# Modulated transformer block with Fourier mixing, windowed attention and gated feed-forward

A Trainium2 kernel in Tile, and a series of changes to it. Each change is traced through the code, then its result is given.

Weight units stream in on `nc.sync` into four `raw` slots; `split_unit` turns each into a high part (ScalarE) and a remainder (VectorE) in the three-slot tags `wh` and `wl`, and TensorE multiplies the parts against split activations such as `hH` and `hL`. Each `next_unit` call splits one unit unless `late` is set, ticks the `Paced` side generators, issues one more `raw` load and pops one unit from `ready`. Before and during the first projection, `mod_cols` loads `wm` tiles on the same `nc.sync` queue, multiplies them by `csz` into the single `md` PSUM slot and writes the modulation columns `msc[0]` and `msh[0]`, which `modulate` applies to the normalised input. Later phases run Fourier mixing and attention beside the gate projection, then the output projection and the feed-forward. Tile derives every semaphore from reads and writes of tiles, and under `tc.manual_schedule()` each queue keeps the order in which the code is written.

## The inputs

The reference program's inputs, by name, type and shape:

~~~text
x_prompt: float32 [1, 128, 2048]
x_sample: float32 [1, 256, 2048]
cache_k: float32 [1, 1, 128, 16, 64]
cache_v: float32 [1, 1, 128, 16, 64]
c: float32 [1, 2048]
c_ctx: float32 [2048]
w_mod: float32 [1, 2048, 12288]
b_mod: float32 [1, 12288]
norm1_g: float32 [1, 2048]
norm2_g: float32 [1, 2048]
w_in: float32 [1, 2048, 4096]
q_norm_g: float32 [1, 64]
k_norm_g: float32 [1, 64]
rpb: float32 [1, 16, 15, 31]
w_na_proj: float32 [1, 1024, 2048]
w_fnet_proj: float32 [1, 1024, 2048]
w_gate: float32 [1, 2048, 4096]
w_o: float32 [1, 2048, 2048]
w_gate_up: float32 [1, 2048, 11264]
w_down: float32 [1, 5632, 2048]
~~~

## The kernel

This version passes the check below. Parts that the changes do not touch are left out, as marked.

~~~python
import functools
import itertools
from collections import deque
from contextlib import ExitStack
import numpy as np
import concourse.bass as bass
import concourse.tile as tile
from concourse import mybir
from concourse._compat import with_exitstack
from concourse.masks import make_identity
F32 = mybir.dt.float32
F32R = mybir.dt.float32r
AF = mybir.ActivationFunctionType
ALU = mybir.AluOpType
AX = mybir.AxisListType
P = 128
D = 2048
KT = D // P
NH = 16
HD = 64
DNA = 1024
DFN = 1024
DFF = 5632
CTX = 128
LAT = 256
TOK = CTX + LAT
NT = TOK // P
EPS = 1e-6
CH = 512
FG = 256
NL, NC = LAT // 2 + 1, CTX // 2 + 1
HALF = NL + NC
MODS = [(0, 1), (1, 2), (3, 4), (7, 4), (11, 4), (15, 1)]
GROUPS = MODS[:3] + [(7, 9)]
ORDER = [6, 7, 0, 1, 2, 3, 4, 5]
DUE = [0, -0.5, 0, 0]
PREP = [1.3, 1.8, 2.3, 2.3]
PAIR = "qk,b,pv,s0 m0,e0 i0,,s1 m1,e1 i1,,t0,v,,t1,,"
RATES = [1.455, 0.5, 1.1, 0.937, 0.452]
FF_PARTS = [8, 8, 8, 8, 8, 4]
def fr(ap):
    return ap.bitcast(F32)
class Paced:
    def __init__(self, gen, rate=1.0, wait=0):
        self.gen, self.rate, self.due, self.live = gen, rate, -wait * rate, True
        self.then = None
    def step(self):
        if self.live and next(self.gen, self) is self:
            self.live = False
            if self.then:
                self.then()
    def tick(self):
        self.due += self.rate
        while self.due > 0.999:
            self.due -= 1.0
            self.step()
    def drain(self):
        while self.live:
            self.step()
class Ahead:
    def __init__(self, load, items, depth):
        self.load, self.items, self.got = load, iter(items), deque()
        for _ in range(depth):
            self.more()
    def more(self):
        for item in self.items:
            self.got.append((item, self.load(*item)))
            break
    def take(self):
        return self.got.popleft()
@with_exitstack
def trunk_kernel(ctx: ExitStack, tc: tile.TileContext, io: dict):
    nc = tc.nc
    PSUM = bass.MemoryType.PSUM
    DRAM = bass.MemoryType.DRAM
# ... lines 76 to 86 left out
    cache_k = io["cache_k"][0, 0].rearrange("l h d -> l (h d)")
    cache_v = io["cache_v"][0, 0].rearrange("l h d -> l (h d)")
    new_k = io["new_k"][0, 0].rearrange("l h d -> l (h d)")
    new_v = io["new_v"][0, 0].rearrange("l h d -> l (h d)")
    yp = io["y_prompt"][0]
    ys = io["y_sample"][0]
    ctx.enter_context(nc.allow_non_contiguous_dma(reason="small gains and the Toeplitz view of rpb"))
    ctx.enter_context(tc.manual_schedule())
    consts = ctx.enter_context(tc.tile_pool(name="consts", bufs=1))
    hpool = ctx.enter_context(tc.tile_pool(name="hpool", bufs=1))
    wpool = ctx.enter_context(tc.tile_pool(name="wpool", bufs=3))
    small = ctx.enter_context(tc.tile_pool(name="small", bufs=4))
    dram = ctx.enter_context(tc.tile_pool(name="dram", bufs=1, space=DRAM))
    small.tile([P, 56], F32, tag="pad", bufs=1, name="pad")
    ids = iter(range(10**9))
    def nm(s):
        return f"{s}{next(ids)}"
    def split(H, L, x):
        nc.scalar.copy(H, x)
        nc.vector.tensor_sub(L, x, fr(H))
    def mm3(out, aH, aL, bH, bL, start, stop):
        nc.tensor.matmul(out, aH, bH, start=start, stop=False)
        nc.tensor.matmul(out, aH, bL, start=False, stop=False)
        nc.tensor.matmul(out, aL, bH, start=False, stop=stop)
    def warm_sqrt():
        warm = small.tile([P, 1], F32, tag="warm", bufs=1, name=nm("warm"))
        nc.scalar.activation(out=warm, in_=ones[:, 0:1], func=AF.Sqrt)
    def inv_sqrt(out, ssq, n, shape):
        v = small.tile(shape, F32, tag="rs_v", name=nm("rsv"))
        s = small.tile(shape, F32, tag="rs_s", name=nm("rss"))
        t = small.tile(shape, F32, tag="rs_t", name=nm("rst"))
        nc.vector.tensor_scalar(v, ssq, 1.0 / n, EPS, op0=ALU.mult, op1=ALU.add)
        yield
        nc.scalar.activation(out=s, in_=v, func=AF.Sqrt)
        yield
        nc.vector.reciprocal(s, s)
        nc.vector.scalar_tensor_tensor(out=t, in0=s, scalar=-0.5, in1=s, op0=ALU.mult, op1=ALU.mult)
        nc.vector.tensor_mul(t, t, v)
        nc.vector.scalar_tensor_tensor(out=out, in0=t, scalar=1.5, in1=s, op0=ALU.add, op1=ALU.mult)
    units = []
    for k0, n in GROUPS:
        units += [(w_in, u, ci * CH, min(k0 + n - u, 2)) for ci in ORDER for u in range(k0, k0 + n, 2)]
    units += [(w_gate, u, c * CH) for c in range(8) for u in range(0, KT, 2)]
# ... lines 130 to 138 left out
    def load_unit(w2, r0, c0, n=2):
        raw = wpool.tile([P, 2, CH], F32, tag="raw", bufs=4, name=nm("wraw"))
        nc.sync.dma_start(
            raw[:, :n], w2[r0 * P : (r0 + n) * P, c0 : c0 + CH].rearrange("(k p) n -> p k n", p=P)
        )
        return raw[:, :n]
    ready = deque()
    front, behind = [], []
    def split_unit():
        if loads.got:
            _, raw = loads.take()
            H = wpool.tile([P, 2, CH], F32R, tag="wh", name=nm("wh"))
            L = wpool.tile([P, 2, CH], F32R, tag="wl", name=nm("wl"))
            n = raw.shape[1]
            split(H[:, :n], L[:, :n], raw)
            ready.append((H, L))
    def mid_unit():
        for p in front:
            p.tick()
    def next_unit(late=False):
        for p in front:
            p.tick()
        if not late:
            split_unit()
        for p in front + behind:
            p.tick()
        loads.more()
        return ready.popleft()
    ident = consts.tile([P, P], F32, tag="ident", name="ident")
    make_identity(nc, ident)
    ones = consts.tile([P, 32], F32, tag="ones", name="ones")
    nc.vector.memset(ones, 1.0)
    csz = consts.tile([P, KT, 32], F32, tag="csz", name="csz")
    nc.vector.memset(csz, 0.0)
    qg8 = consts.tile([P, 1], F32, tag="qg8", name="qg8")
    rq = consts.tile([P, NT, NH], F32, tag="rq", name="rq")
    hH = [None] * KT
    hL = [None] * KT
    def new_h(kt):
        hH[kt] = hpool.tile([P, TOK], F32R, tag=f"tH{kt}", name=nm(f"hH{kt}_"))
        hL[kt] = hpool.tile([P, TOK], F32R, tag=f"tL{kt}", name=nm(f"hL{kt}_"))
        return hH[kt], hL[kt]
    s_qkvu = [dram.tile([P, NT, CH], F32, tag=f"sq{i}", name=f"s_qkvu{i}") for i in range(8)]
    s_gate = [dram.tile([P, 4, TOK], F32, tag=f"sg{i}", name=f"s_gate{i}") for i in range(8)]
    s_row = {
        ty: [dram.tile([1, D], F32, tag=f"row{ty}{c}", name=f"s_row{ty}{c}") for c in range(2)] for ty in (2, 3, 4, 5)
    }
    s_rpb = dram.tile([7, NH, 64, P], F32, tag="rpb", name="s_rpb")
    def expand_rpb():
        for i in range(7):
            src = bass.AP(io["rpb"].tensor, (4 + i) * 31 + 15 - 63, [[465, NH], [0, 64], [1, P]])
            nc.sync.dma_start(s_rpb[i], src)
            yield
    ng = consts.tile([P, 2, KT], F32, tag="ng", name="ng")
    bcol = consts.tile([P, 2 * KT], F32, tag="bcol", name="bcol")
    msc = [consts.tile([P, KT, 2], F32, tag=f"msc{i}", name=f"msc{i}") for i in range(2)]
    msh = [consts.tile([P, KT, 2], F32, tag=f"msh{i}", name=f"msh{i}") for i in range(2)]
# ... lines 196 to 199 left out
    with ExitStack() as ph:
        ps = ph.enter_context(tc.tile_pool(name="ps", bufs=4, space=PSUM))
        pa = ph.enter_context(tc.tile_pool(name="pa", bufs=3, space=PSUM))
        pmd = ph.enter_context(tc.tile_pool(name="pmd", bufs=1, space=PSUM))
        def mm_tile():
            return ps.tile([P, CH], F32, tag="mm", name=nm("mm"))
        def at_tile():
            return pa.tile([P, CH], F32, tag="at", name=nm("at"))
        ring = itertools.cycle([mm_tile] * 4 + [at_tile] * 3)
        def acc_tile():
            return next(ring)()
        def md_tile():
            return pmd.tile([P, CH], F32, tag="md", name=nm("md"))
        def mod_rows(ty):
            def load(cc, k):
                wm = rpool.tile([P, 2, CH], F32, tag="wm", bufs=3, name=nm("wmr"))
                c0 = ty * D + cc * 2 * CH
                nc.sync.dma_start(
                    wm, w_mod[k * P : (k + 1) * P, c0 : c0 + 2 * CH].rearrange("p (i n) -> p i n", i=2)
                )
                return wm
            src = Ahead(load, [(cc, k) for cc in range(2) for k in range(KT)], 3)
            yield
            for cc in range(2):
                acc = rpool.tile([P, 2, 2, CH], F32, tag="acc", name=nm("accr"))
                row = rpool.tile([P, CH], F32, tag="row", name=nm("row"))
# ... lines 226 to 231 left out
                for k in range(KT):
                    _, wm = src.take()
                    for cnd in range(2):
                        if cnd:
# ... lines 236 to 239 left out
                        else:
                            nc.vector.scalar_tensor_tensor(
                                out=acc[:, cnd], in0=wm, scalar=sc, in1=acc[:, cnd], op0=ALU.mult, op1=ALU.add
                            )
                    src.more()
                    yield
                yield
# ... lines 247 to 261 left out
        def columns(ty):
            r = rpool.tile([32, P], F32, tag="colr", name=nm("colr"))
# ... lines 264 to 281 left out
        def mod_cols(groups, alloc, depth, cols):
            def load(kt0, n, k0):
                w = n * P
                nk = cols // w
                wm = alloc([P, 2, nk, w], "wm")
                for ty in range(2):
                    col = ty * D + kt0 * P
                    nc.sync.dma_start(
                        wm[:, ty],
                        w_mod[k0 * P : (k0 + nk) * P, col : col + w].rearrange("(k p) n -> p k n", p=P),
                    )
                return wm
            items = [(kt0, n, k0) for kt0, n in groups for k0 in range(0, KT, cols // (n * P))]
            src = Ahead(load, items, depth - 1)
            yield
            src.more()
            yield
            for kt0, n in groups:
                if kt0 == 1:
                    src.more()
                w = n * P
                nk = cols // w
                pm = md_tile()
                for k0 in range(0, KT, nk):
                    _, wm = src.take()
                    for kk in range(0, nk, 2):
                        for ty in range(2):
                            for par in range(2):
                                k = k0 + kk + par
                                q = 32 * (2 * ty + par)
                                nc.tensor.matmul(
                                    pm[q : q + 32, :w], csz[:, k, :], wm[:, ty, kk + par, :],
                                    start=k < 2, stop=k >= KT - 2, tile_position=(0, q), skip_group_check=True,
                                )
                    src.more()
                    if k0 + nk < KT:
                        yield
                rows = alloc([P, w], "mrow")
                nc.scalar.copy(rows, pm[:, :w])
                yield
                yield
                pt = md_tile()
                for j in range(n):
                    nc.tensor.matmul(
                        pt[:, j * 4 : j * 4 + 4], rows[:, j * P : (j + 1) * P], sel, start=True, stop=True
                    )
                m = pt[:, : n * 4].rearrange("p (k i c) -> p k i c", i=2, c=2)
                yield
                def bc(ap):
                    return ap.unsqueeze(2).to_broadcast([P, n, 2])
                nc.vector.tensor_add(msh[0][:, kt0 : kt0 + n, :], m[:, :, 0], bc(bcol[:, kt0 : kt0 + n]))
                d = msc[0][:, kt0 : kt0 + n, :]
                nc.vector.tensor_add(d, m[:, :, 1], bc(bcol[:, KT + kt0 : KT + kt0 + n]))
                nc.vector.scalar_tensor_tensor(
                    out=d, in0=d, scalar=1.0, in1=bc(ng[:, 0, kt0 : kt0 + n]), op0=ALU.add, op1=ALU.mult
                )
                yield
        with ExitStack() as pha:
            wmp = phm.enter_context(tc.tile_pool(name="wmp", bufs=3, side="right"))
            cpool = pha.enter_context(tc.tile_pool(name="cpool", bufs=12))
            tmp = pha.enter_context(tc.tile_pool(name="tmpa", bufs=2))
            def c6(shape, name):
                return cpool.tile(shape, F32, tag="c6", name=nm(name))
            def wme(shape, name):
                return wmp.tile(shape, F32, tag=name, bufs=3 if name == "wm" else 1, name=nm(name))
            rows_c = tmp.tile([32, P], F32, tag="rows_c", bufs=1, name="rows_c")
            nc.scalar.dma_start(rows_c[0:16], io["c_ctx"].rearrange("(k p) -> k p", p=P))
            nc.scalar.dma_start(rows_c[16:32], io["c"][0].rearrange("(k p) -> k p", p=P))
            xc = []
            for cc in range(4):
                t = c6([P, NT, CH], "xc")
                nc.sync.dma_start(
                    t[:, 1:3, :], xs[:, cc * CH : (cc + 1) * CH].rearrange("(t p) d -> p t d", p=P)
                )
                nc.sync.dma_start(t[:, 0, :], xp[:, cc * CH : (cc + 1) * CH])
                xc.append(t)
            mods = mod_cols(MODS, wme, 2, 1024)
            next(mods)
            loads = Ahead(load_unit, units, 1)
            next(mods)
            for _ in range(3):
                loads.more()
            rows_n = tmp.tile([64, P], F32, tag="rows_n", bufs=1, name="rows_n")
            nc.gpsimd.dma_start(rows_n[0:16], io["norm1_g"][0].rearrange("(k p) -> k p", p=P))
            nc.gpsimd.dma_start(rows_n[16:32], io["norm2_g"][0].rearrange("(k p) -> k p", p=P))
            nc.gpsimd.dma_start(rows_n[32:64], b_mod[0 : 2 * D].rearrange("(k p) -> k p", p=P))
            sel = consts.tile([P, 4], F32, tag="sel", name="sel")
            nc.gpsimd.dma_start(sel, io["selector"])
            qg = consts.tile([P, 2], F32, tag="qg", name="qg")
            for j in range(2):
                nc.gpsimd.dma_start(qg[j * HD : (j + 1) * HD, 0:1], io["q_norm_g"].rearrange("o d -> d o"))
                nc.gpsimd.dma_start(qg[j * HD : (j + 1) * HD, 1:2], io["k_norm_g"].rearrange("o d -> d o"))
            kg_row = consts.tile([P, HD], F32, tag="kg_row", name="kg_row")
            nc.gpsimd.dma_start(kg_row, io["k_norm_g"][0].partition_broadcast(P))
            wmask = consts.tile([P, HD], F32, tag="wmask", name="wmask")
            nc.gpsimd.dma_start(wmask, io["winmask"])
            pt = at_tile()
            nc.tensor.transpose(pt[:, 0:32], rows_c, ident[:32, :32])
            nc.scalar.activation(
                out=csz[:, :, 0:2], in_=pt[:, 0:32].rearrange("p (c k) -> p k c", c=2), func=AF.Silu
            )
            warm_sqrt()
            ssx = small.tile([P, NT, 4], F32, tag="ssx", bufs=1, name="ssx")
            xT = []
            for cc in range(4):
                xT.append(c6([P, 4, TOK], "xT"))
                for k in range(4):
                    o = acc_tile()
                    for t in (1, 2, 0):
                        nc.tensor.transpose(o[:, t * P : (t + 1) * P], xc[cc][:, t, k * P : (k + 1) * P], ident)
                    nc.vector.tensor_copy(xT[cc][:, k], o[:, :TOK])
                for t in (1, 2, 0):
                    junk = tmp.tile([P, CH], F32, tag="junk", bufs=1, name=nm("junk"))
                    nc.scalar.activation(
                        out=junk, in_=xc[cc][:, t], func=AF.Square, accum_out=ssx[:, t, cc : cc + 1]
                    )
                if cc == 1:
                    pt = at_tile()
                    nc.tensor.transpose(pt[:, 0:64], rows_n, ident[:64, :64])
                    nc.vector.tensor_copy(ng, pt[:, 0:32].rearrange("p (i k) -> p i k", i=2))
                    nc.vector.tensor_copy(bcol, pt[:, 32:64])
                    nc.vector.tensor_scalar_mul(qg8, qg[:, 0:1], HD**-0.5)
            ss1 = small.tile([P, NT], F32, tag="ss1", bufs=1, name="ss1")
            nc.vector.tensor_reduce(out=ss1, in_=ssx, axis=AX.X, op=ALU.add)
            r1 = small.tile([P, NT], F32, tag="r1", bufs=1, name="r1")
            for _ in inv_sqrt(r1, ss1, D, [P, NT]):
                pass
            o = at_tile()
            for t in range(NT):
                nc.tensor.transpose(o[:, t * P : (t + 1) * P], r1[:, t : t + 1].to_broadcast([P, P]), ident)
            rB = tmp.tile([P, TOK], F32, tag="rB", bufs=1, name="rB1")
            nc.scalar.copy(rB, o[:, :TOK])
            scaled = [0]
            def scale():
                for kt in range(KT):
                    v = xT[kt // 4][:, kt % 4]
                    nc.vector.tensor_mul(v, v, rB)
                    scaled[0] = kt + 1
                    yield
# ... lines 421 to 423 left out
            def modulate(kt):
                while scaled[0] <= kt:
                    scales.step()
                v = xT[kt // 4][:, kt % 4]
                H, L = new_h(kt)
                f = tmp.tile([P, TOK], F32, tag="hf", name=nm("hf"))
# ... lines 430 to 432 left out
                ]
                if kt == 0:
                    for sl, sc, sh in conds:
                        nc.vector.tensor_scalar(f[:, sl], v[:, sl], sc, sh, op0=ALU.mult, op1=ALU.add)
                        nc.scalar.copy(H[:, sl], f[:, sl])
                    nc.vector.tensor_sub(L, f, fr(H))
                    return
                for sl, sc, sh in conds:
                    nc.scalar.activation(out=f[:, sl], in_=v[:, sl], func=AF.Identity, scale=sc, bias=sh)
                split(H, L, f)
            next(mods)
            split_unit()
            loads.more()
            for _ in range(4):
                next(mods)
            prepared = [0]
            def prepare():
                for k0, n in MODS:
                    for _ in range(KT * n // 8 + 3 if k0 else 0):
                        next(mods)
                        yield
                    for kt in range(k0, k0 + n):
                        modulate(kt)
                        prepared[0] = kt + 1
                        yield
            prep = Paced(prepare())
            rows_psum["tile"] = md_tile
            def rows_and_columns():
                for ty in (2, 4, 3, 5):
                    yield from mod_rows(ty)
                    if ty in (3, 4):
                        yield
                        yield from columns(ty)
                    rows_done.add(ty)
                    yield
            rows = Paced(rows_and_columns(), RATES[0])
            def rows_until(ty):
                while ty not in rows_done:
                    rows.step()
            def with_rows():
                nonlocal rpool
                phm.close()
                rpool = phr.enter_context(tc.tile_pool(name="rpool", bufs=1, side="right"))
                behind.append(rows)
            prep.then = with_rows
            while prepared[0] < 1:
                prep.step()
            split_unit()
            loads.more()
            behind += [scales, prep]
            acc = {}
            def after(ci):
                a = acc[ci]
                if not 2 <= ci < 4:
                    nc.sync.dma_start(s_qkvu[ci], a)
                if 4 <= ci < 6:
                    nc.sync.dma_start(new_v[:, (ci - 4) * CH : (ci - 3) * CH], a[:, 0])
                if ci >= 4:
                    return
# ... lines 492 to 494 left out
                ss = small.tile([P, NT, 8], F32, tag="ssqk", name=nm("ssqk"))
# ... lines 496 to 500 left out
                else:
                    rk = small.tile([P, NT, 8], F32, tag="rk", name=nm("rk"))
# ... lines 503 to 507 left out
                    nk = tmp.tile([P, 8, HD], F32, tag="junk", bufs=1, name=nm("nk"))
# ... lines 509 to 511 left out
                    )
            for gi, (k0, n) in enumerate(GROUPS):
                prep.due, prep.rate = DUE[gi], PREP[gi]
                if gi == len(GROUPS) - 1:
                    behind.append(Paced(expand_rpb()))
                for ci in ORDER:
                    po = [(mm_tile if gi < len(GROUPS) - 1 else acc_tile)() for _ in range(NT)]
                    if gi == 0:
                        acc[ci] = c6([P, NT, CH], "acc")
                    for u in range(k0, k0 + n, 2):
                        wH, wL = next_unit()
                        while prepared[0] < min(u + 2, k0 + n):
                            prep.step()
                        for t in range(NT):
# ... lines 526 to 531 left out
                            if u + 2 >= k0 + n:
# ... lines 533 to 537 left out
                                else:
                                    nc.vector.tensor_add(a, a, po[t])
                    if gi == len(GROUPS) - 1:
                        behind.append(Paced(after(ci)))
            behind.remove(rows)
# ... lines 543 to 545 left out
        fo = ph.enter_context(tc.tile_pool(name="fourier", bufs=1))
        gst = ph.enter_context(tc.tile_pool(name="gst", bufs=4))
        fHs, fLs = (fo.tile([P, 8, TOK], F32R, tag=n, name=n) for n in ("fH", "fL"))
        fH, fL = ([f[:, i] for i in range(8)] for f in (fHs, fLs))
        aT = [None] * 8
        def fourier():
            with ExitStack() as st:
                fc = st.enter_context(tc.tile_pool(name="fconst", bufs=1))
                fw = st.enter_context(tc.tile_pool(name="fwork", bufs=1))
                def table(shape, src):
                    raw = fw.tile(shape, F32, tag="fraw", bufs=2, name=nm("fraw"))
                    nc.sync.dma_start(raw, src)
                    return raw
                def split_table(name, raw):
                    H, L = (fc.tile(raw.shape, F32R, tag=name + x, name=nm(name + x)) for x in "HL")
                    split(H, L, raw)
                    return H, L
                def load_u(g):
                    return table([P, NT, FG], s_qkvu[6 + g // 2][:, :, (g % 2) * FG : (g % 2 + 1) * FG])
                sums = [
                    [fw.tile([P, 2, 2, HALF], F32R, tag=f"A{x}{cc}", name=f"A{x}{cc}") for x in "HL"]
                    for cc in range(2)
                ]
                def positions(gi, cc):
                    s = slice(cc * P, (cc + 1) * P)
                    AH, AL = sums[cc]
# ... lines 572 to 578 left out
                    mm3(o2[:, :256], uH[:, 0, s], uL[:, 0, s], ctxH, ctxL, True, True)
                    for sl, src in (
                        (slice(0, NL), o[:, : 2 * NL]), (slice(NL, HALF), o2[:, : 2 * NC]),
                    ):
                        split(AH[:, :, gi, sl], AL[:, :, gi, sl], src.rearrange("p (s n) -> p s n", s=2))
                def channels(pair, cp):
                    parts = []
                    for sn in range(2):
                        w = slice(sn * FG + cp * P, sn * FG + (cp + 1) * P)
                        o = at_tile()
                        for cc in range(2):
                            AH, AL = sums[cc]
# ... lines 591 to 596 left out
                    so = fw.tile([P, 2, HALF], F32, tag="so", name=nm("so"))
                    nc.scalar.copy(so, odd)
                    f = fw.tile([P, 2, TOK], F32, tag="f", name=nm("f"))
# ... lines 600 to 621 left out
                for pair in range(2):
# ... lines 623 to 634 left out
                    if pair:
                        for got, load in ((qks, load_qk), (biases, load_bias), (vs, load_v)):
                            got.append(Ahead(load, [(hp,) for hp in range(8)], 1))
                    for cp in range(2):
                        channels(pair, cp)
# ... lines 640 to 643 left out
        def attention():
            br = ph.enter_context(tc.tile_pool(name="branch", bufs=1))
            for i in range(8):
                aT[i] = br.tile([P, TOK], F32, tag=f"aT{i}", name=f"aT{i}")
            with ExitStack() as st:
                wk = st.enter_context(tc.tile_pool(name="awk", bufs=1))
                values = None
                for hp in range(8):
                    values = yield from attention_pair(hp, wk, values)
                yield
                yield
                values()
        qks, vs, biases = [], [], []
        def load_qk(hp):
            ci, co = hp // 4, (hp % 4) * P
            qp = ald.tile([P, NT, P], F32, tag="qp", name=nm("qp"))
            kp = ald.tile([P, 4, P], F32, tag="kp", name=nm("kp"))
            nc.sync.dma_start(qp, s_qkvu[ci][:, :, co : co + P])
            nc.sync.dma_start(kp[:, 0:3], s_qkvu[2 + ci][:, :, co : co + P])
            nc.sync.dma_start(kp[:, 3], cache_k[:, hp * P : (hp + 1) * P])
            return qp, kp
        def load_v(hp):
            ci, co = hp // 4, (hp % 4) * P
            vp = ald.tile([P, 4, P], F32, tag="vp", name=nm("vp"))
            nc.sync.dma_start(vp[:, 0:3], s_qkvu[4 + ci][:, :, co : co + P])
            nc.sync.dma_start(vp[:, 3], cache_v[:, hp * P : (hp + 1) * P])
            return vp
        def load_bias(hp):
            bp = ald.tile([P, 2, 6, HD], F32, tag="bp", name=nm("bp"))
            for j in range(2):
                for rr in range(2):
                    src = bass.AP(
                        s_rpb.tensor, s_rpb.offset + ((1 - rr) * NH + 2 * hp + j) * 64 * P + 63,
                        [[P - 1, HD], [NH * 64 * P, 6], [1, HD]],
                    )
                    nc.sync.dma_start(bp[rr * HD : (rr + 1) * HD, j], src)
            return bp
        def attention_pair(hp, wk, values_before):
            (_, (qp, kp)), (_, bp), (_, vp) = qks[0].take(), biases[0].take(), vs[0].take()
            t = {}
            sc = wk.tile([P, 2, 896], F32, tag="sc", name=nm("sc"))
# ... lines 685 to 688 left out
            def turned():
# ... lines 690 to 695 left out
                qH = t["qH"] = wk.tile([P, TOK], F32R, tag="qH", name=nm("qH"))
                qL = t["qL"] = wk.tile([P, TOK], F32R, tag="qL", name=nm("qL"))
# ... lines 698 to 701 left out
                kH = t["kH"] = wk.tile([P, 4 * P], F32R, tag="kH", name=nm("kH"))
                kL = t["kL"] = wk.tile([P, 4 * P], F32R, tag="kL", name=nm("kL"))
# ... lines 704 to 709 left out
                nc.vector.tensor_sub(kL[:, TOK:], pk[:, TOK:], fr(kH[:, TOK:]))
                qks[0].more()
            def masked():
                b12 = bp.rearrange("p j e c -> p (j e) c")
                nc.vector.tensor_add(b12, b12, wmask.unsqueeze(1).to_broadcast([P, 12, HD]))
            def scores(qt):
# ... lines 716 to 718 left out
                def products(cols, q, k):
                    for i, (qx, kx) in enumerate(((qH, kH), (qH, kL), (qL, kH))):
                        for j in range(2):
                            nc.tensor.matmul(
                                po[j][:, cols], qx[rows[j], q], kx[rows[j], k], start=i == 0, stop=i == 2,
                                tile_position=(j * HD, 0),
                            )
# ... lines 726 to 745 left out
                if qt:
                    biases[0].more()
            def maxima(qt):
                mx = t["mx", qt] = small.tile([P, 4], F32, tag="mx", name=nm("mx"))
                nc.vector.tensor_reduce(
                    out=mx[:, 0:2], in_=sc[:, :, qt * TOK : (qt + 1) * TOK], axis=AX.X, op=ALU.max, negate=True
                )
                if qt == 0:
                    nc.vector.tensor_reduce(
                        out=mx[:, 2:4], in_=sc[:, :, 2 * TOK :], axis=AX.X, op=ALU.max, negate=True
                    )
            def exps(qt):
                mx = t["mx", qt]
                sm = t["sm", qt] = small.tile([P, 4], F32, tag="sm", name=nm("sm"))
                for i, (j, sl) in enumerate(halves[qt]):
                    nc.scalar.activation(
                        out=sc[:, j, sl], in_=sc[:, j, sl], func=AF.Exp, bias=mx[:, i : i + 1],
                        accum_out=sm[:, i : i + 1],
                    )
            def inverses(qt):
                sm = t["sm", qt]
                n = len(halves[qt])
                nc.vector.reciprocal(sm[:, :n], sm[:, :n])
                for i, (j, sl) in enumerate(halves[qt]):
                    nc.scalar.activation(
                        out=sc[:, j, sl], in_=sc[:, j, sl], func=AF.Copy, scale=sm[:, i : i + 1]
                    )
            def keys_first(qt):
                if not qt:
                    t["pt"] = [wk.tile([P, 16, P], F32R, tag=f"pt{i}", name=nm("pt")) for i in "HL"]
# ... lines 776 to 786 left out
            def split_v():
                v = t["v"] = wk.tile([P, 4, 4, HD], F32R, tag="v", name=nm("v"))
                vj = vp.rearrange("p k (j d) -> p k j d", j=2)
                nc.scalar.copy(v[:, :, 0::3], vj)
                nc.vector.tensor_sub(v[:, :, 1:3], vj, fr(v[:, :, 0::3]))
                vs[0].more()
            def values():
                v, pt = t["v"], t["pt"]
# ... lines 795 to 806 left out
                lo = wk.tile([P, TOK], F32, tag="lo", name=nm("lo"))
# ... lines 808 to 811 left out
            def before():
                if values_before:
                    values_before()
# ... lines 815 to 825 left out
        ald = pha.enter_context(tc.tile_pool(name="ald", bufs=1, side="right"))
        def branches():
            yield from fourier()
            yield from attention()
        br_work = Paced(branches())
        rows.rate = RATES[1]
        front += [br_work, rows]
        behind.remove(rows)
        for fc8 in range(8):
            po = [mm_tile() for _ in range(4)]
            for u in range(0, KT, 2):
                wH, wL = next_unit()
                for f in range(4):
# ... lines 839 to 844 left out
                    if u == KT - 2:
                        st = gst.tile([P, TOK], F32, tag="st", name=nm("gst"))
# ... lines 847 to 852 left out
        bs = ph.enter_context(tc.tile_pool(name="bsplit", bufs=1))
        aH, aL = (
            [bs.tile([P, TOK], F32R, tag=f"{n}{i}", name=f"{n}{i}") for i in range(8)] for n in ("aH", "aL")
        )
        def split_a():
            for i in range(0, 8, 2):
                split(aH[i], aL[i], aT[i])
                split(aH[i + 1], aL[i + 1], aT[i + 1])
                yield
        def load_gates(f4, i):
            g = bs.tile([P, 4, TOK], F32, tag="gl", bufs=3, name=nm("gl"))
            nc.sync.dma_start(g, s_gate[i * 4 + f4])
            return g
        behind.append(Paced(split_a()))
        rows.rate = RATES[2]
        gates = Ahead(load_gates, [(f4, i) for f4 in range(4) for i in (1, 0)], 3)
        mixH, mixL = [None] * KT, [None] * KT
        def mixed(f4, gl):
            for f in range(4):
                kt = f4 * 4 + f
                mixH[kt], mixL[kt] = new_h(kt)
                nc.vector.tensor_add(gl[0][:, f], gl[0][:, f], gl[1][:, f])
                split(mixH[kt], mixL[kt], gl[0][:, f])
                if f == 3:
                    gates.more()
                    gates.more()
                yield
        for f4 in range(4):
# ... lines 881 to 901 left out
    ps = ctx.enter_context(tc.tile_pool(name="ps8", bufs=4, space=PSUM))
    pa = ctx.enter_context(tc.tile_pool(name="pa8", bufs=3, space=PSUM))
    pmd = ctx.enter_context(tc.tile_pool(name="pmd8", bufs=1, space=PSUM))
    def mm_tile():
        return ps.tile([P, CH], F32, tag="mm8", name=nm("mm"))
    def at_tile():
        return pa.tile([P, CH], F32, tag="at8", name=nm("at"))
    ring = itertools.cycle([mm_tile] * 4 + [at_tile] * 3)
    def acc_tile():
        return next(ring)()
    rows_psum["tile"] = lambda: pmd.tile([P, CH], F32, tag="md8", name=nm("md"))
    x2p = ctx.enter_context(tc.tile_pool(name="x2p", bufs=1))
    x2 = [x2p.tile([P, NT, CH], F32, tag=f"x2_{i}", name=f"x2_{i}") for i in range(4)]
    gb = [None] * 4
    def load_rows(pool, ty, cc):
        gb[cc] = pool.tile([P, 2, CH], F32, tag=f"gb{cc}", name=nm("gb"))
        for cnd in range(2):
            nc.sync.dma_start(
                gb[cc][:, cnd], s_row[ty][cnd][0, cc * CH : (cc + 1) * CH].partition_broadcast(P)
            )
            yield
    pho = ctx.enter_context(ExitStack())
    xtp = pho.enter_context(tc.tile_pool(name="xtp", bufs=1))
    tmp = pho.enter_context(tc.tile_pool(name="tmpo", bufs=2))
    x2T = [xtp.tile([P, 4, TOK], F32, tag=f"x2T{i}", name=f"x2T{i}") for i in range(4)]
    ssx = small.tile([P, NT, 4], F32, tag="ssx", bufs=1, name="ssx2")
    def load_residual(cc):
        nc.sync.dma_start(xin[cc][:, 0, :], xp[:, cc * CH : (cc + 1) * CH])
        yield
        nc.sync.dma_start(
            xin[cc][:, 1:3, :], xs[:, cc * CH : (cc + 1) * CH].rearrange("(t p) d -> p t d", p=P)
        )
        rows_until(2)
        yield from load_rows(xtp, 2, cc)
    def transposed(cc):
        for k in range(4):
            kt = cc * 4 + k
            o = at_tile()
            for t in range(NT):
                nc.tensor.transpose(o[:, t * P : (t + 1) * P], x2[cc][:, t, k * P : (k + 1) * P], ident)
            for cnd, sl in ((0, slice(0, CTX)), (1, slice(CTX, TOK))):
                nc.scalar.activation(
                    out=x2T[cc][:, k, sl], in_=o[:, sl], func=AF.Copy, scale=msc[1][:, kt, cnd : cnd + 1]
                )
            yield
    rows.rate = RATES[3]
    xin = [None] * 4
    for cc in range(4):
        xin[cc] = xtp.tile([P, NT, CH], F32, tag="xin", bufs=2, name=nm("xin"))
        behind.append(Paced(load_residual(cc)))
        po = [acc_tile() for _ in range(NT)]
        for u in range(0, KT, 2):
            if cc == 3 and u == KT - 4:
                rows.rate = 0
            if cc == 3 and u == 8:
                warm_sqrt()
            wH, wL = next_unit(late=cc == 3 and u == KT - 2)
            if u == 2 and cc:
                rows_until(4)
                behind.append(Paced(transposed(cc - 1)))
            for t in range(NT):
# ... lines 963 to 966 left out
                if u == KT - 2:
                    d = tmp.tile([P, CH], F32, tag="d", name=nm("d"))
                    nc.vector.tensor_mul(d, po[t], gb[cc][:, min(t, 1)])
                    nc.vector.tensor_add(x2[cc][:, t], xin[cc][:, t], d)
                    junk = tmp.tile([P, CH], F32, tag="junk", name=nm("junk"))
# ... lines 972 to 974 left out
    ss2 = small.tile([P, NT], F32, tag="ss1", bufs=1, name="ss2")
    nc.vector.tensor_reduce(out=ss2, in_=ssx, axis=AX.X, op=ALU.add)
    r2 = small.tile([P, NT], F32, tag="r1", bufs=1, name="r2")
# ... lines 978 to 984 left out
    rB = tmp.tile([P, TOK], F32, tag="rB", bufs=1, name="rB")
    nc.scalar.copy(rB, o[:, :TOK])
    def normed():
        for k0 in range(0, KT, 2):
# ... lines 989 to 991 left out
            for kt in (k0, k0 + 1):
                H, L = new_h(kt)
# ... lines 994 to 1005 left out
            if k0 in (2, 4, 6, 8):
                next(last_chunk)
            yield
    norm = Paced(normed())
# ... lines 1010 to 1014 left out
    def split_act(i, sg, cH, cL):
        for f in range(4):
            split(cH[i + f], cL[i + f], sg[:, f])
            yield
    def gated():
        rows_until(5)
        phr.close()
        pool = phr.enter_context(tc.tile_pool(name="gbp", bufs=1, side="right"))
        for cc in range(4):
            yield from load_rows(pool, 5, cc)
        for cc in range(4):
            for t in range(NT):
                v = facc[cc][:, t]
                nc.vector.tensor_mul(v, v, gb[cc][:, min(t, 1)])
                nc.vector.tensor_add(x2[cc][:, t], x2[cc][:, t], v)
                yield
    f0 = 0
    for part, nf in enumerate(FF_PARTS):
# ... lines 1033 to 1037 left out
        for c4 in range(nf // 4):
            for half in (1, 0):
                po = [acc_tile() for _ in range(4)]
                for u in range(0, KT, 2):
                    wH, wL = next_unit()
                    if u == KT - 2 and facc is None:
                        norm.drain()
                        rows.rate = RATES[4]
                        pho.close()
                        actp = phf.enter_context(tc.tile_pool(name="actp", bufs=1))
                        facc = [actp.tile([P, NT, CH], F32, tag=f"fa{i}", name=f"facc{i}") for i in range(4)]
                        ftmp = phf.enter_context(tc.tile_pool(name="tmpf", bufs=2))
                    for f in range(4):
# ... lines 1051 to 1056 left out
                        if half:
                            if f == 0:
                                sg = ftmp.tile([P, 4, TOK], F32, tag="sg", name=nm("sg"))
                            nc.scalar.activation(out=sg[:, f], in_=po[f][:, :TOK], func=AF.Silu)
                        else:
                            i = c4 * 4 + f
                            nc.vector.tensor_mul(sg[:, f], sg[:, f], po[f][:, :TOK])
                            cH[i] = actp.tile([P, TOK], F32R, tag=f"cH{i}", name=nm("cH"))
                            cL[i] = actp.tile([P, TOK], F32R, tag=f"cL{i}", name=nm("cL"))
# ... lines 1066 to 1069 left out
        for cc in range(4):
            po = [acc_tile() for _ in range(NT)]
            for u in range(0, nf, 2):
                wH, wL = next_unit()
                for t in range(NT):
# ... lines 1075 to 1084 left out
                    else:
                        d = ftmp.tile([P, CH], F32, tag="d", bufs=1, name=nm("d"))
# ... lines 1087 to 1092 left out
    def dft(n, scale):
        a = 2.0 * np.pi * (np.outer(np.arange(n), np.arange(n)) % n) / n
        return np.cos(a) * scale, np.sin(a) * scale
# ... lines 1096 to 1111 left out
_INS = [
# ... lines 1113 to 1115 left out
_OUTS = [
# ... lines 1117 to 1119 left out
def kernel(**inputs):
# ... lines 1121 to 1125 left out
    for name, a in {**given, **_tables()}.items():
        arrays[f"in_{name}"] = a
        io[name] = nc.dram_tensor(f"in_{name}", a.shape, mybir.dt.from_np(a.dtype), kind="ExternalInput").ap()
    for name, shape in _OUTS:
        io[name] = nc.dram_tensor(f"out_{name}", shape, F32, kind="ExternalOutput").ap()
# ... lines 1131 to 1135 left out
~~~

## The check

Each version is built for the chip and then run in the instruction-level simulator with its race detector on. The run must end, and the outputs must be finite and agree with the reference within bounds. A version can fail by a data race (a PSUM bank conflict among them), a semaphore race, a deadlock, NaN or inf, wrong values, a read of memory that it has not written, or a refusal by the build. The simulator fills memory that was never written with NaN and refuses most reads of bytes that still belong to an earlier tile. Tile gives a tile its slot at its first write; tiles of one tag take their slots in the order in which the code first writes them, while other ready work may be reordered; a deadlock over slots is found when the kernel is built.

## Change 1, to the kernel above

~~~diff
--- before.py
+++ after.py
@@ -30,11 +30,11 @@
 FG = 256
 NL, NC = LAT // 2 + 1, CTX // 2 + 1
 HALF = NL + NC
-MODS = [(0, 1), (1, 2), (3, 4), (7, 4), (11, 4), (15, 1)]
-GROUPS = MODS[:3] + [(7, 9)]
+MODS = [(k, 2) for k in range(0, KT, 2)]
+GROUPS = [(0, 2), (2, 4), (6, 10)]
 ORDER = [6, 7, 0, 1, 2, 3, 4, 5]
-DUE = [0, -0.5, 0, 0]
-PREP = [1.3, 1.8, 2.3, 2.3]
+DUE = [-1, 0, 0]
+PREP = [2.2, 2.4, 2.4]
 PAIR = "qk,b,pv,s0 m0,e0 i0,,s1 m1,e1 i1,,t0,v,,t1,,"
 RATES = [1.455, 0.5, 1.1, 0.937, 0.452]
 FF_PARTS = [8, 8, 8, 8, 8, 4]
@@ -292,13 +292,12 @@
                     )
                 return wm
             items = [(kt0, n, k0) for kt0, n in groups for k0 in range(0, KT, cols // (n * P))]
-            src = Ahead(load, items, depth - 1)
+            src = Ahead(load, items, 1)
             yield
-            src.more()
+            for _ in range(depth - 1):
+                src.more()
             yield
             for kt0, n in groups:
-                if kt0 == 1:
-                    src.more()
                 w = n * P
                 nk = cols // w
                 pm = md_tile()
@@ -380,7 +379,6 @@
             nc.scalar.activation(
                 out=csz[:, :, 0:2], in_=pt[:, 0:32].rearrange("p (c k) -> p k c", c=2), func=AF.Silu
             )
-            warm_sqrt()
             ssx = small.tile([P, NT, 4], F32, tag="ssx", bufs=1, name="ssx")
             xT = []
             for cc in range(4):
@@ -443,7 +441,12 @@
             next(mods)
             split_unit()
             loads.more()
-            for _ in range(4):
+            for _ in range(2):
+                next(mods)
+                loads.more()
+                next(mods)
+            loads.more()
+            for _ in range(2):
                 next(mods)
             prepared = [0]
             def prepare():
~~~

The change regroups the modulation columns into pairs and the projection into three groups, reworks the `wm` prefetch, drops the early `warm_sqrt`, and adds three `loads.more()` calls among the `next(mods)` calls. Two things are to be checked: whether the `raw` loads queued ahead can get their four slots without a circular wait, and whether `msc[0]` and `msh[0]` are written before `modulate(0)` reads them.

One `raw` load comes from `Ahead` and three follow. `split_unit` frees the first and load 5 is written. The new lines among the `next(mods)` calls write loads 6, 7 and 8 with no split between; load 9 follows split 2. `next_unit` call 1 splits unit 3 and writes load 10. With four slots, load 10 needs split 6, which belongs to call 4, while 6 to 9 hold all slots.

`PREP[0]` of 2.2 from `DUE[0]` of -1 gives one `prep` step in call 1 and two each in calls 2 and 3. Call 2 writes the `wm` load for the second pair's third chunk, behind load 10 on `nc.sync`. Call 3 multiplies that chunk, then runs `nc.scalar.copy(rows, pm[:, :w])`. Split 6 stands behind this copy, and the Trainium skill (PSUM — Partial Sum Buffer) makes ScalarE strict FIFO. So load 10 waits for split 6, split 6 for the copy, the copy for the `wm` tile, and that tile for load 10.

The columns hold: nine `next(mods)` calls precede `modulate(0)`, and the ninth writes `msh[0]` and `msc[0]`. The build stops on the `raw` slots.

Verdict: it deadlocks.

Result: the version deadlocked.

~~~text
DeadlockException: Deadlock detected!
Tile wraw76_409 (needed by I-410, InstDMACopy from kernel.py::141) is waiting for a slot of tag 'raw' of pool 'wpool' (bufs=4); all of that tag's slots are held by wraw54_343, wraw58_369, wraw59_371, wraw66_391.
If the tiles on a line above must be live at the same time, raise bufs= for their tag or give some of them another tag.
  line 1134, in kernel: with tile.TileContext(nc) as tc:
~~~

## Change 2, to the kernel above

~~~diff
--- before.py
+++ after.py
@@ -355,7 +355,7 @@
                 )
                 nc.sync.dma_start(t[:, 0, :], xp[:, cc * CH : (cc + 1) * CH])
                 xc.append(t)
-            mods = mod_cols(MODS, wme, 2, 1024)
+            mods = mod_cols(MODS, wme, 3, 1024)
             next(mods)
             loads = Ahead(load_unit, units, 1)
             next(mods)
~~~

The change raises the `depth` argument of `mod_cols` from 2 to 3, so one more `wm` tile is requested ahead. Two things are to be checked: whether each `wm` load beyond the three slots waits only on matmuls that can run without later `nc.sync` loads, and whether the `raw` loads queued behind it arrive without a circular wait through `split_unit`.

`Ahead` now starts with two `wm` loads and `src.more()` adds a third, filling three slots. In the first group each further load takes the slot of the chunk just multiplied. At `kt0 == 1` the extra `src.more()` waits for the matmuls written just below it, whose tile is already loaded. From then on a load waits for the following chunk, one step later inside a group. These matmuls need no later load.

Across a group boundary the wait is longer. With `PREP` 1.3, 1.8 and 2.3, a last chunk and the next group's first chunk fall in `next_unit` calls 4 and 8, 13 and 17, 20 and 24. Call m splits unit m + 2 and writes `raw` load m + 6 after its ticks, so loads up to m + 5 precede the waiting `wm` load.

Ahead of that first chunk on TensorE stand units up to m + 3. The emptying of unit m + 2's PSUM, and the `msc[0]` work that frees `md`, stand behind split m + 4 or an earlier one. Raw m + 4 is loaded, so the chunk runs, the `wm` slot frees and the queued `raw` loads follow. No circle forms.

Verdict: it passes the check.

Result: the version passed the check.

## Change 3, on top of change 2

~~~diff
--- before.py
+++ after.py
@@ -30,11 +30,11 @@
 FG = 256
 NL, NC = LAT // 2 + 1, CTX // 2 + 1
 HALF = NL + NC
-MODS = [(0, 1), (1, 2), (3, 4), (7, 4), (11, 4), (15, 1)]
-GROUPS = MODS[:3] + [(7, 9)]
+MODS = [(k, 2) for k in range(0, KT, 2)]
+GROUPS = [(0, 2), (2, 4), (6, 10)]
 ORDER = [6, 7, 0, 1, 2, 3, 4, 5]
-DUE = [0, -0.5, 0, 0]
-PREP = [1.3, 1.8, 2.3, 2.3]
+DUE = [-1, 0, 0]
+PREP = [2.2, 2.4, 2.4]
 PAIR = "qk,b,pv,s0 m0,e0 i0,,s1 m1,e1 i1,,t0,v,,t1,,"
 RATES = [1.455, 0.5, 1.1, 0.937, 0.452]
 FF_PARTS = [8, 8, 8, 8, 8, 4]
@@ -292,13 +292,12 @@
                     )
                 return wm
             items = [(kt0, n, k0) for kt0, n in groups for k0 in range(0, KT, cols // (n * P))]
-            src = Ahead(load, items, depth - 1)
+            src = Ahead(load, items, 1)
             yield
-            src.more()
+            for _ in range(depth - 1):
+                src.more()
             yield
             for kt0, n in groups:
-                if kt0 == 1:
-                    src.more()
                 w = n * P
                 nk = cols // w
                 pm = md_tile()
@@ -359,8 +358,6 @@
             next(mods)
             loads = Ahead(load_unit, units, 1)
             next(mods)
-            for _ in range(3):
-                loads.more()
             rows_n = tmp.tile([64, P], F32, tag="rows_n", bufs=1, name="rows_n")
             nc.gpsimd.dma_start(rows_n[0:16], io["norm1_g"][0].rearrange("(k p) -> k p", p=P))
             nc.gpsimd.dma_start(rows_n[16:32], io["norm2_g"][0].rearrange("(k p) -> k p", p=P))
@@ -380,7 +377,6 @@
             nc.scalar.activation(
                 out=csz[:, :, 0:2], in_=pt[:, 0:32].rearrange("p (c k) -> p k c", c=2), func=AF.Silu
             )
-            warm_sqrt()
             ssx = small.tile([P, NT, 4], F32, tag="ssx", bufs=1, name="ssx")
             xT = []
             for cc in range(4):
@@ -401,6 +397,8 @@
                     nc.vector.tensor_copy(ng, pt[:, 0:32].rearrange("p (i k) -> p i k", i=2))
                     nc.vector.tensor_copy(bcol, pt[:, 32:64])
                     nc.vector.tensor_scalar_mul(qg8, qg[:, 0:1], HD**-0.5)
+                if cc == 2:
+                    warm_sqrt()
             ss1 = small.tile([P, NT], F32, tag="ss1", bufs=1, name="ss1")
             nc.vector.tensor_reduce(out=ss1, in_=ssx, axis=AX.X, op=ALU.add)
             r1 = small.tile([P, NT], F32, tag="r1", bufs=1, name="r1")
@@ -475,7 +473,7 @@
                 rpool = phr.enter_context(tc.tile_pool(name="rpool", bufs=1, side="right"))
                 behind.append(rows)
             prep.then = with_rows
-            while prepared[0] < 1:
+            while prepared[0] < GROUPS[0][1]:
                 prep.step()
             split_unit()
             loads.more()
~~~

The change regroups the modulation columns into pairs and the projection into three groups, reworks the `wm` prefetch, removes three early `loads.more()` calls, moves `warm_sqrt`, and prepares the whole first group up front. Two things are to be checked: whether the `next(mods)` calls before `prepare` carry the first pair through its `msc[0]` and `msh[0]` writes, and whether `ready` holds a unit at every `popleft`.

For the pair (0, 2), `w` is 256 and `nk` is 1024 // 256 = 4, so `k0` takes four values. The first two `next(mods)` calls only load. Calls 3 to 6 multiply the four chunks, and call 6 also copies `rows`; call 7 reaches the second bare `yield`, call 8 builds `pt`, and call 9 writes `msh[0]` and `msc[0]`. In the version it starts from, the first group had one column and two chunks, so call 7 made these writes.

The count of calls stays at seven: two early, one before `split_unit()`, and four in `for _ in range(4):`. `prepare` makes none for `k0` of 0, because its range is `KT * n // 8 + 3 if k0 else 0`. `while prepared[0] < GROUPS[0][1]:` therefore goes straight into `modulate(0)`, whose `nc.vector.tensor_scalar` takes its scale from `msc[0]`. No writer stands before this read, so Tile has nothing to make it wait for. Call 9 comes only in the turn for `k0` of 2.

`ready` holds: two `split_unit` calls fill it with two units, and a `next_unit` call without `late` appends one before its `popleft`. The unwritten `msc[0]` is what is read.

Verdict: it reads memory that it has not written, or goes out of bounds.

Result: the version read memory that it had not written, or went out of bounds.

~~~text
RuntimeError: Attempt to read data for sbuf tensor msc0_110 (id: 13) accessed memory that's uninitialized
~~~
